# A change to a kernel

A Trainium2 kernel in raw Bass for eight cores. Each change is traced through the code before it is run; then its result is given, and at the end why.

## The inputs

From the reference program:

~~~python
D_MODEL = 2048
BATCH = 2
SEQ = 4096
DEPTH = 1
DEC_BATCH = 4
DEC_SEQ = 2048
MIX_WIDTH = D_MODEL
ATTN_WIDTH = MIX_WIDTH // 2
FOURIER_WIDTH = MIX_WIDTH - ATTN_WIDTH
HEAD_DIM = 128
N_HEADS = ATTN_WIDTH // HEAD_DIM
N_FOURIER_GROUPS = 4
FOURIER_GROUP_DIM = FOURIER_WIDTH // N_FOURIER_GROUPS
ROPE_THETA = 500000.0
ROPE_DIM = HEAD_DIM // 4
DILATED_PATTERNS = ((128, 1), (512, 4), (2048, 16))
QUERY_BLOCK = 128
RMS_EPS = 1e-6
IN_WIDTH = 4 * ATTN_WIDTH + 2 * FOURIER_WIDTH
def setup_inputs(seed: int = 0) -> dict:
    key = jax.random.key(seed)
    ks = jax.random.split(key, 8)
    nrm = jax.random.normal
    f32 = jnp.float32
    return {
        'x_prompt': nrm(ks[0], (BATCH, SEQ, D_MODEL), f32),
        'x_sample': nrm(ks[1], (DEC_BATCH, DEC_SEQ, D_MODEL), f32),
        'rms_gain': 1.0 + 0.02 * nrm(ks[2], (DEPTH, D_MODEL), f32),
        'w_in': nrm(ks[3], (DEPTH, D_MODEL, IN_WIDTH), f32) * (D_MODEL ** -0.5),
        'q_norm_gain': 1.0 + 0.02 * nrm(ks[4], (DEPTH, HEAD_DIM), f32),
        'k_norm_gain': 1.0 + 0.02 * nrm(ks[5], (DEPTH, HEAD_DIM), f32),
        'w_fourier': nrm(ks[6], (DEPTH, N_FOURIER_GROUPS, FOURIER_GROUP_DIM, FOURIER_GROUP_DIM), f32) * (FOURIER_GROUP_DIM ** -0.5),
        'w_out': nrm(ks[7], (DEPTH, MIX_WIDTH, D_MODEL), f32) * (MIX_WIDTH ** -0.5),
    }
~~~

## The kernel

This version passes the check below. Parts that the changes do not touch are left out, as marked.

~~~python
import math
from contextlib import ExitStack
import numpy as np
import ml_dtypes
import concourse.bass as bass
import concourse.mybir as mybir
from concourse.bass_utils import run_bass_kernel_spmd
F32 = mybir.dt.float32
BF16 = mybir.dt.bfloat16
AF = mybir.ActivationFunctionType
ALU = mybir.AluOpType
NT = 2048
DM = 2048
EPS = 1e-6
ATT_SCALE = 128 ** -0.5
BF = ml_dtypes.bfloat16
NXQ = 6
NW = 5
NA = 4
NS = 3
NO = 5
NP = 4
NX = 4
# ... lines 24 to 39 stand in the diff
        self.kind, self.idx, _ = UNITS[unit]
        self.where, self.b = where, b
        self.own = where == "own"
        self.sub = sub
        self.head = 2 * self.idx + sub
# ... lines 45 to 55 stand in the diff
    for n, it in enumerate(items):
        it.n = n
        it.first = it.unit not in seen
        seen.add(it.unit)
        if it.kind == "u" and it.own:
            n_dve += 1
            it.freed = ("dve", n_dve)
        else:
            it.ot = n_ot % NO
            n_ot += 1
            it.ot_before = ot_stores[it.ot]
            ot_stores[it.ot] += 2 if (it.kind in "kv" and not it.own) else 1
            if it.qk:
                it.q = n_qk
                n_qk += 1
                n_dve += 1
                it.freed = ("dve", n_dve)
            else:
                n_act += 1
                it.freed = ("act", n_act)
# ... lines 76 to 84 stand in the diff
    if it.own and it.sub == 0 and it.b == 3:
        if it.kind == "u" and it.idx >= 1:
            return it.idx - 1
        if it.kind == "gf" and it.idx == 2:
            return 3
    return None
def last_item(unit):
    return max(it.n for it in ITEMS if it.unit == unit)
def last_of_block(block):
    return max(it.n for it in ITEMS if it.where == "oth" and BLOCK0["oth"] + it.b == block)
VBASE = {1: 0, 4: 17, 16: 37}
N_BLOCKS = 24
N_GROUPS = 12
MASK_ROW = "LLLLabRRRRLabababR"
def score_blocks():
# ... lines 100 to 102 left out
    for g, (d, residues, j0) in enumerate(groups):
        nq = 16 // d
        for parity in range(2):
            pieces, kinds = [], ""
            for n, r in enumerate(residues):
                js = range(j0, j0 + 4) if d < 16 else [0]
                for i in range(nq + 1):
# ... lines 110 to 115 left out
                    pieces.append(dict(d=d, first_key=r + d * t0, q0=q0, c0=c0, ncol=128 * len(mine),
                                       v=VBASE[d] + r * (nq + 1) + i))
                    kinds += "".join("L" if i == 0 else "R" if i == nq else "b" if j == i else "a" for j in mine)
            blocks.append(dict(group=g, d=d, r=residues[0], parity=parity, pieces=pieces,
# ... lines 120 to 129 left out
SLICES = [(1, 2, 16, 16), (1025, 2, 16, 16), (0, 4, 0, 8), (2, 4, 8, 8)]
NG = 4
def build(debug=False):
    nc = bass.Bass("TRN2", target_bir_lowering=False)
    def D(name, shape, dt, kind="ExternalInput"):
        return nc.dram_tensor(name, shape, dt, kind=kind).ap()
    x_own = D("x_own", [NT, DM], F32)
    x_t = D("x_t", [N_XB, 4, 128, 2048], F32)
# ... lines 138 to 147 left out
    rope_d = D("rope", [2, 32, 1024 + NT], F32)
    masks_d = D("masks", [128, 128 * len(MASK_ROW)], BF16)
    dft_d = D("dft", [128, 48, 512], BF16)
    csm_d = D("csm", [128, 4, 2, 256], BF16)
    sgn_d = D("sgn", [128, 4], F32)
    y = D("y", [NT, DM], F32, kind="ExternalOutput")
    KS = D("KS", [8, 128, 4096], BF16, kind="Internal")
    VS = D("VS", [8, 128, 4096], BF16, kind="Internal")
    QS = D("QS", [8, 128, NT], BF16, kind="Internal")
    GAS = D("GAS", [8, 128, NT], BF16, kind="Internal")
    GFS = D("GFS", [8, 128, NT], BF16, kind="Internal")
    UOS = D("UOS", [8, 128, NT], BF16, kind="Internal")
    US = D("US", [32, 128, 1024], BF16, kind="Internal")
    with ExitStack() as st:
        sem = lambda name: st.enter_context(nc.semaphore(name))
        def SB(stack, name, shape, dt):
            return stack.enter_context(nc.sbuf_tensor("sb_" + name, shape, dt))
        def PS(stack, name, shape, dt):
            return stack.enter_context(nc.psum_tensor("ps_" + name, shape, dt))
        def SBn(stack, name, n, shape, dt):
            return [SB(stack, "%s%d" % (name, i), shape, dt) for i in range(n)]
        def PSn(stack, name, n, shape, dt):
            return [PS(stack, "%s%d" % (name, i), shape, dt) for i in range(n)]
        ident = SB(st, "ident", [128, 128], BF16)
        ones = SB(st, "ones", [128, 128], BF16)
        pswap = SB(st, "pswap", [128, 128], BF16)
        qg_t = SB(st, "qg_t", [128, 1], F32)
        kg_t = SB(st, "kg_t", [128, 1], F32)
        sgn = SB(st, "sgn", [128, 4], F32)
        with ExitStack() as sA:
            hTa = SB(sA, "hTa", [128, 16, NT], BF16)
            wbf = SBn(sA, "wbf", NW, [128, 16, 256], BF16)
            ot = SBn(sA, "ot", NO, [128, 512], BF16)
            with ExitStack() as s2:
                hTb = SB(s2, "hTb", [128, 16, 1024], BF16)
                with ExitStack() as s3:
                    xq = SBn(s3, "xq", NXQ, [128, 4, 512], F32)
                    sqb = SBn(s3, "sqb", 2, [128, 2, 512], F32)
                    xacc = SBn(s3, "xacc", 2, [128, 512], F32)
                    onesf = SB(s3, "onesf", [128, 128], F32)
                    g16 = SB(s3, "g16", [128, 16], F32)
                    rstd = SBn(s3, "rstd", 2, [128, 512], F32)
                with ExitStack() as s3:
                    cosT = SB(s3, "cosT", [32, 1024 + NT], F32)
                    sinT = SB(s3, "sinT", [32, 1024 + NT], F32)
                    sq = SBn(s3, "sq", NS, [128, 512], BF16)
                    rs = SBn(s3, "rs", NS, [128, 512], F32)
                    t1 = SBn(s3, "t1_", NS, [32, 512], F32)
# ... lines 196 to 209 stand in the diff
            with ExitStack() as s2:
                pacc = PSn(s2, "pacc", NA, [128, 512], F32)
                pss = PSn(s2, "pss", 2, [128, 512], F32)
                ppq = PSn(s2, "ppq", 2, [128, 512], F32)
                pg = [pss[0], pss[1], ppq[0], ppq[1]]
        with ExitStack() as sM:
# ... lines 216 to 228 stand in the diff
                mk = SB(s2, "mk", [128, 128 * len(MASK_ROW)], BF16)
                psc = PSn(s2, "psc", 2, [128, 512], F32)
                pnum = PSn(s2, "pnum", 2, [128, 512], F32)
# ... lines 232 to 242 stand in the diff
                    yo = SBn(s2, "yo", NX, [128, 512], F32)
                    py = PSn(s2, "py", 4, [128, 512], F32)
        d_c = sem("d_c")
        d_xq = [sem("d_xq%d" % i) for i in range(NXQ)]
        d_w = [sem("d_w%d" % i) for i in range(NW)]
        d_rope = sem("d_rope")
        d_uo = [sem("d_uo%d" % i) for i in range(2)]
        d_ot = [sem("d_ot%d" % i) for i in range(NO)]
        d_ug = [sem("d_ug%d" % i) for i in range(NG)]
        d_mk = sem("d_mk")
        d_hv = [sem("d_hv%d" % i) for i in range(2)]
        d_hk = [sem("d_hk%d" % i) for i in range(2)]
        d_hq = [sem("d_hq%d" % i) for i in range(2)]
        d_ga = sem("d_ga")
        d_TB = [sem("d_TB%d" % i) for i in range(2)]
        d_ur = [sem("d_ur%d" % i) for i in range(4)]
# ... lines 259 to 271 left out
        s_acc = sem("s_acc")
# ... lines 273 to 289 left out
        s_pv = sem("s_pv")
# ... lines 291 to 317 left out
        def tokens(it):
            return norm_dest(BLOCK0[it.where] + it.b)
        def sp_load_x(h, block, quarter):
            n = 4 * block + quarter
            if n >= NXQ:
                h.wait_ge(s_h, n - NXQ + 1)
            h.dma_start(out=xq[n % NXQ][:], in_=x_t[block, quarter].rearrange("p (c t) -> p c t", c=4)
                        ).then_inc(d_xq[n % NXQ], 16)
# ... lines 326 to 329 left out
        def sp_store_group(h, g):
            for k in range(16):
                n = 16 * g + k
                h.wait_ge(s_ug, n + 1)
                h.dma_start(out=US[2 * k:2 * k + 2, :, 256 * g:256 * g + 256].rearrange("t p c -> p t c"),
                            in_=ug[n % NG][:]).then_inc(d_ug[n % NG], 16)
        def sp_store_block(h, it):
            tsl = slice(512 * it.b, 512 * it.b + 512)
            if it.qk:
# ... lines 339 to 344 left out
            elif it.kind == "ga":
                h.dma_start(out=GAS[it.head, :, tsl], in_=src).then_inc(d_ot[it.ot], 16)
            elif it.kind == "gf":
                h.dma_start(out=GFS[it.head, :, tsl], in_=src).then_inc(d_ot[it.ot], 16)
            elif it.kind == "u":
                h.dma_start(out=UOS[it.head, :, tsl], in_=src).then_inc(d_ot[it.ot], 16)
            else:
                T = KS if it.kind == "k" else VS
                if it.own:
                    at = 1024 + 512 * it.b
                    h.dma_start(out=T[it.head, :, at:at + 512], in_=src).then_inc(d_ot[it.ot], 16)
                else:
                    h.dma_start(out=T[it.head, :, tsl], in_=src).then_inc(d_ot[it.ot], 16)
                    at = 3072 + 512 * it.b
# ... lines 359 to 383 stand in the diff
                    if not it.qk and not (it.own and it.kind == "u"):
                        sp_store_block(h, it)
                    g = group_after(it)
                    if g is not None:
                        sp_store_group(h, g)
                if n >= 2 and ITEMS[n - 2].qk:
                    sp_store_block(h, ITEMS[n - 2])
        def sp_load_head(h, hd):
            sl = hd % 2
            if hd >= 2:
                h.wait_ge(s_vt, N_VT * (hd - 1))
                h.wait_ge(s_sc, N_BLOCKS * (hd - 1))
                h.wait_ge(s_q16, hd - 1)
            h.dma_start(out=vT[sl][:], in_=VS[hd]).then_inc(d_hv[sl], 16)
            h.dma_start(out=kT[sl][:], in_=KS[hd]).then_inc(d_hk[sl], 16)
            h.dma_start(out=qT[sl][:], in_=QS[hd]).then_inc(d_hq[sl], 16)
        def sp_load_TB(h, i):
            first, step, tile, n = SLICES[i]
            if i >= 2:
                h.wait_ge(s_po, 8 * (i - 1))
            at = {16: 16 * i, 8: 16 * i - 8 * (i - 2)}[n]
# ... lines 405 to 411 stand in the diff
            h.dma_start(out=ident[:], in_=ident_d).then_inc(d_c, 16)
            h.dma_start(out=ones[:], in_=ones_d).then_inc(d_c, 16)
            h.dma_start(out=pswap[:], in_=pswap_d).then_inc(d_c, 16)
            h.dma_start(out=qg_t[:], in_=qg).then_inc(d_c, 16)
            h.dma_start(out=kg_t[:], in_=kg).then_inc(d_c, 16)
# ... lines 417 to 422 stand in the diff
            h.wait_ge(s_acc, len(ITEMS))
            h.wait_ge(s_rot, N_QK)
            h.wait_ge(s_evD, N_EV["dve"])
            h.wait_ge(s_evA, N_EV["act"])
            for o in range(NO):
                h.wait_ge(d_ot[o], 16 * OT_STORES[o])
            for k in range(NG):
                h.wait_ge(d_ug[k], 16 * 64 // NG)
            h.wait_ge(s_fq, 8)
            h.dma_start(out=mk[:], in_=masks_d).then_inc(d_mk, 16)
            sp_load_head(h, 0)
            h.dma_start(out=gaT[:], in_=GAS[0]).then_inc(d_ga, 16)
            for hd in range(8):
                if hd + 1 < 8:
# ... lines 437 to 450 stand in the diff
            sp_load_TB(h, 2)
            sp_load_TB(h, 3)
            h.wait_ge(s_mixF, 32)
            for n in range(64 + 1):
                if n < 64:
                    g, t = n // 16, n % 16
                    if n >= NX:
                        h.wait_ge(s_yo, n - NX + 1)
                    h.dma_start(out=xr[n % NX][:],
                                in_=x_own[128 * t:128 * t + 128, 512 * g:512 * g + 512]).then_inc(d_xr[n % NX], 16)
                if n >= 1:
                    g, t = (n - 1) // 16, (n - 1) % 16
                    h.wait_ge(s_yo, n)
# ... lines 464 to 467 left out
        def pool_load_unit(h, u):
            if u >= NW:
                h.wait_ge(s_acc, last_item(u - NW) + 1)
            kind, i, _ = UNITS[u]
            h.dma_start(out=wbf[u % NW][:], in_=w_in[W_COL[kind] + i].rearrange("p (c n) -> p c n", c=16)
                        ).then_inc(d_w[u % NW], 16)
        def pool_x_sum(h, m):
            block, k = m // 8, m % 8
            if k == 0:
                return
            h.wait_ge(s_xh, m + 1)
            if k >= 2:
                h.wait_ge(s_xa, 7 * block + k - 1)
            h.tensor_tensor(out=xacc[block % 2][:], in0=xacc[block % 2][:], in1=sqb[m % 2][:, 0, :],
                            op=ALU.add).then_inc(s_xa, 1)
        def pool_rotate(h, it):
            p = it.q % NS
            at = 512 * it.b + (1024 if it.own else 0)
            tsl = slice(at, at + 512)
            h.wait_ge(s_evD, it.freed[1])
            h.wait_ge(d_rope, 32)
            h.tensor_tensor(out=t1[p][:], in0=ot[it.ot][0:32, :], in1=cosT[:, tsl], op=ALU.mult).then_inc(s_t1, 1)
            h.wait_ge(s_t1, it.q + 1)
            h.wait_ge(s_t2, it.q + 1)
            h.tensor_tensor(out=ot[it.ot][0:32, :], in0=t1[p][:], in1=t2[p][:], op=ALU.add).then_inc(s_rot, 1)
        def pool_fold_odd(h, ct):
            f = fg[ct % 2]
            h.wait_ge(s_fs, ct + 1)
            if ct >= 2:
                h.wait_ge(s_g, 16 * (ct // 2))
            h.tensor_tensor(out=f[:, 2049:3072], in0=ud[:, 1:1024], in1=ud[:, 2047:1024:-1], op=ALU.add)
# ... lines 499 to 504 stand in the diff
                pool_load_unit(h, u)
            for m in range(8):
# ... lines 507 to 524 stand in the diff
                        h.memset(fg[ck][:, 512:513], 0.0)
                        h.memset(fx[ck][:], 0.0).then_inc(s_z, 1)
                if n >= 2 and ITEMS[n - 2].qk:
                    pool_rotate(h, ITEMS[n - 2])
                if n < len(ITEMS) and ITEMS[n].own and ITEMS[n].kind == "u" and ITEMS[n].b == 3:
                    pool_fold_odd(h, ITEMS[n].head)
            h.wait_ge(s_acc, len(ITEMS))
            h.wait_ge(s_evD, N_EV["dve"])
            h.wait_ge(s_evA, N_EV["act"])
            for o in range(NO):
                h.wait_ge(d_ot[o], 16 * OT_STORES[o])
            for k in range(NG):
                h.wait_ge(d_ug[k], 16 * 64 // NG)
            h.wait_ge(s_fq, 8)
            for hd in range(8 + 1):
                if hd < 8:
                    h.wait_ge(d_hq[hd % 2], 16 * (hd // 2 + 1))
                    if hd >= 1:
                        h.wait_ge(s_sc, N_BLOCKS * hd - 8)
                    h.tensor_copy(out=q4[:].rearrange("p (r m) -> p r m", r=4),
                                  in_=qT[hd % 2][:].rearrange("p (m r) -> p r m", r=4)).then_inc(s_q4, 1)
                    if hd >= 1:
                        h.wait_ge(s_sc, N_BLOCKS * hd)
                    h.tensor_copy(out=q16[:].rearrange("p (r m) -> p r m", r=16),
                                  in_=qT[hd % 2][:].rearrange("p (m r) -> p r m", r=16)).then_inc(s_q16, 1)
# ... lines 550 to 555 left out
            h.wait_ge(s_pv, 8 * N_BLOCKS)
            for g in range(4):
                if g == 2:
                    h.wait_ge(s_mixF, 32)
                wt = wo01 if g < 2 else wo23
# ... lines 561 to 565 left out
        def pe_x_sum(h, block):
            h.wait_ge(s_xa, 7 * block + 7)
            if block >= 2:
                h.wait_ge(s_xl, block - 1)
            h.matmul(pss[block % 2][:], lhsT=onesf[:], rhs=xacc[block % 2][:], start=True, stop=True).then_inc(s_sum, 1)
# ... lines 571 to 576 left out
        def pe_item(h, it):
            a = it.n % NA
            sl = it.unit % NW
            if it.first:
                h.wait_ge(d_w[sl], 16 * (it.unit // NW + 1))
# ... lines 582 to 584 left out
            block = BLOCK0[it.where] + it.b
            for c in range(16):
                if c % 4 == 0:
                    h.wait_ge(s_h, 4 * block + c // 4 + 1)
                m = h.matmul(pacc[a][:], lhsT=wbf[sl][:, c, 128 * it.sub:128 * it.sub + 128], rhs=src[:, c, :],
                             start=c == 0, stop=c == 15)
                if c == 15:
                    m.then_inc(s_acc, 1)
        def pe_maps(h):
# ... lines 594 to 597 left out
            for k, (g, s, ck) in enumerate(GM_PIECES):
                if k >= 4:
                    h.wait_ge(s_Gm, k - 3)
                for ek in range(2):
                    m = h.matmul(pg[k % 4][:, 0:256], lhsT=csm[:, s, ek, 128 * ck:128 * ck + 128],
                                 rhs=wfb[:, g, ek, :], start=ek == 0, stop=ek == 1)
                    if ek == 1:
                        m.then_inc(s_gm, 1)
        def pe_group(h, g):
# ... lines 607 to 610 left out
            for k in range(16):
# ... lines 612 to 614 left out
                for half in range(2):
                    tile = 2 * k + half
                    parts = [(fg[ck][:, 128 * tile:128 * tile + 128], ROW_SET[tile], ck) for ck in range(2)]
                    if tile in PADDED:
                        parts += [(fx[ck][:, PADDED[tile], :], 0, ck) for ck in range(2)]
                    for j, (rows, s, ck) in enumerate(parts):
                        m = h.matmul(pg[n % 4][:, 256 * half:256 * half + 256], lhsT=rows, rhs=Gm[:, g, s, ck, :],
                                     start=j == 0, stop=j == len(parts) - 1)
                m.then_inc(s_g, 1)
        def pe_proj(h):
            pe_x_sum(h, 0)
            for n in range(len(ITEMS) + 2):
                if n < len(ITEMS):
                    it = ITEMS[n]
# ... lines 629 to 636 stand in the diff
                if n >= 1 and n - 1 < len(ITEMS) and ITEMS[n - 1].qk:
                    q = ITEMS[n - 1].q
                    h.wait_ge(s_sq, q + 1)
                    if q >= 2:
                        h.wait_ge(s_ln, q - 1)
                    else:
                        h.wait_ge(s_xl, N_XB)
                    h.matmul(pss[q % 2][:], lhsT=ones[:], rhs=sq[q % NS][:], start=True, stop=True).then_inc(s_pss, 1)
                if n >= 2 and ITEMS[n - 2].qk:
                    it = ITEMS[n - 2]
                    q = it.q
                    h.wait_ge(s_evD, it.freed[1])
                    if q >= 2:
                        h.wait_ge(s_t2, q - 1)
                    h.matmul(ppq[q % 2][:], lhsT=pswap[:], rhs=ot[it.ot][:], start=True, stop=True).then_inc(s_ppq, 1)
        def pe_vtrans(h, hd, g):
# ... lines 653 to 662 left out
            for j, (vi, k0, d) in enumerate(VT_GROUPS[g]):
                m = h.transpose(out=pvt[n % 2][:, j, :], in_=vT[sl][:, k0:k0 + 127 * d + 1:d], identity=ident[:])
                if j == len(VT_GROUPS[g]) - 1:
                    m.then_inc(s_vt, 1)
        def pe_scores(h, hd, b):
            sl = hd % 2
            n = N_BLOCKS * hd + b
# ... lines 670 to 679 left out
            q = {1: qT[sl], 4: q4, 16: q16}[block["d"]]
            h.matmul(psc[n % 2][:], lhsT=ident[:], rhs=mk[:, block["mask"]:block["mask"] + 512], start=True, stop=False)
            for k, p in enumerate(block["pieces"]):
                d, k0, q0, c0, ncol = p["d"], p["first_key"], p["q0"], p["c0"], p["ncol"]
                last = k == len(block["pieces"]) - 1
                m = h.matmul(psc[n % 2][:, c0:c0 + ncol], lhsT=kT[sl][:, k0:k0 + 127 * d + 1:d],
# ... lines 686 to 698 left out
        def pe_values(h, hd, b):
            n = N_BLOCKS * hd + b
# ... lines 701 to 708 left out
            for k, p in enumerate(block["pieces"]):
                cols = slice(p["c0"], p["c0"] + p["ncol"])
                h.matmul(pnum[bank][:, cols], lhsT=Vd[hd % 2][:, p["v"], :], rhs=PT[n % NP][:, cols],
                         start=not odd and k == 0, stop=odd and k == len(block["pieces"]) - 1)
            h.matmul(pden[bank][:], lhsT=ones[:], rhs=PT[n % NP][:], start=not odd, stop=odd).then_inc(s_pv, 1)
        def pe_program(h):
            h.wait_ge(d_c, 128)
            pe_proj(h)
            h.wait_ge(d_mk, 16)
            for g in range(N_VT):
                pe_vtrans(h, 0, g)
            for n in range(8 * N_BLOCKS + 2):
                if n < 8 * N_BLOCKS:
                    hd, b = n // N_BLOCKS, n % N_BLOCKS
                    pe_scores(h, hd, b)
                    if hd + 1 < 8 and b in VT_AFTER:
                        pe_vtrans(h, hd + 1, VT_AFTER[b])
                if n >= 2:
                    pe_values(h, (n - 2) // N_BLOCKS, (n - 2) % N_BLOCKS)
            h.wait_ge(s_aN, 8 * N_GROUPS)
# ... lines 729 to 734 stand in the diff
                        h.wait_ge(s_mixF, n - 7)
                    for k in range(k_tiles):
                        if e == 0 and i == 0 and k % 8 == 0:
# ... lines 738 to 744 stand in the diff
            h.wait_ge(s_mixF, 32)
            for n in range(64):
                g, t = n // 16, n % 16
                wt = wo01 if g < 2 else wo23
                l0 = 512 * (g % 2)
                if t == 0:
                    h.wait_ge(d_wo[g], 32)
                if n >= 4:
                    h.wait_ge(s_yo, n - 3)
                for c in range(16):
                    m = h.matmul(py[n % 4][:], lhsT=mixT[:, c, 128 * t:128 * t + 128], rhs=wt[:, c, l0:l0 + 512],
                                 start=c == 0, stop=c == 15)
                    if c == 15:
                        m.then_inc(s_py, 1)
        def act_x_square(h, m):
            n = m // 2
            h.wait_ge(d_xq[n % NXQ], 16 * (n // NXQ + 1))
            if m >= 2:
                block, k = (m - 2) // 8, (m - 2) % 8
                if k == 0:
                    h.wait_ge(s_xh, m - 1)
                else:
                    h.wait_ge(s_xa, 7 * block + k)
            h.activation(out=sqb[m % 2][:], in_=xq[n % NXQ][:, 2 * (m % 2):2 * (m % 2) + 2, :],
                         func=AF.Square).then_inc(s_xs, 1)
        def act_x_root(h, block):
            h.wait_ge(s_sum, block + 1)
            if block >= 2:
                h.wait_ge(s_h, 4 * (block - 1))
            h.activation(out=rstd[block % 2][:], in_=pss[block % 2][:], func=AF.Ln, scale=1.0 / DM,
                         bias=EPS).then_inc(s_xl, 1)
            h.wait_ge(s_xl, block + 1)
            h.activation(out=rstd[block % 2][:], in_=rstd[block % 2][:], func=AF.Exp, scale=-0.5).then_inc(s_xr, 1)
        def act_group(h, g):
            for k in range(16):
                n = 16 * g + k
                h.wait_ge(s_g, n + 1)
                if n >= NG:
                    h.wait_ge(d_ug[n % NG], 16 * (n // NG))
                h.copy(out=ug[n % NG][:], in_=pg[n % 4][:].rearrange("p (t c) -> p t c", t=2)).then_inc(s_ug, 1)
        def act_proj(h):
            for m in range(8):
                act_x_square(h, m)
            act_x_root(h, 0)
            for n in range(len(ITEMS) + 1):
# ... lines 790 to 798 stand in the diff
                        for k, (g, s, ck) in enumerate(GM_PIECES):
                            h.wait_ge(s_gm, k + 1)
                            h.copy(out=Gm[:, g, s, ck, :], in_=pg[k % 4][:, 0:256]).then_inc(s_Gm, 1)
                    h.wait_ge(s_acc, n + 1)
                    if it.qk:
                        if it.q >= NS:
                            h.wait_ge(s_pss, it.q - NS + 1)
                        h.activation(out=sq[it.q % NS][:], in_=pacc[a][:], func=AF.Square).then_inc(s_sq, 1)
                    elif not (it.own and it.kind == "u"):
                        if it.ot_before:
                            h.wait_ge(d_ot[it.ot], 16 * it.ot_before)
                        if it.kind in "vu":
# ... lines 811 to 818 stand in the diff
                if n >= 1 and ITEMS[n - 1].qk:
                    q = ITEMS[n - 1].q
                    h.wait_ge(s_pss, q + 1)
                    if q >= NS:
                        h.wait_ge(s_evD, QK_FREED[q - NS])
                    h.activation(out=rs[q % NS][:], in_=pss[q % 2][:], func=AF.Ln, scale=1.0 / 128,
                                 bias=EPS).then_inc(s_ln, 1)
                    h.wait_ge(s_ln, q + 1)
                    h.activation(out=rs[q % NS][:], in_=rs[q % NS][:], func=AF.Exp, scale=-0.5).then_inc(s_rs, 1)
        def act_vd(h, hd, g):
            n = N_VT * hd + g
            h.wait_ge(s_vt, n + 1)
            if hd >= 2:
                h.wait_ge(s_pv, N_BLOCKS * (hd - 1))
            k = len(VT_GROUPS[g])
            h.copy(out=Vd[hd % 2][:, 8 * g:8 * g + k, :], in_=pvt[n % 2][:, 0:k, :]).then_inc(s_vdA, 1)
        def act_program(h):
# ... lines 836 to 838 left out
            for n in range(8 * N_BLOCKS + 5):
                hd, b = n // N_BLOCKS, n % N_BLOCKS
                if n < 8 * N_BLOCKS:
                    h.wait_ge(s_sc, n + 1)
                    if n >= NP:
                        h.wait_ge(s_pv, n - NP + 1)
                    h.activation(out=PT[n % NP][:], in_=psc[n % 2][:], func=AF.Exp, scale=ATT_SCALE).then_inc(s_pt, 1)
                    if hd + 1 < 8 and VT_AFTER.get(b, 1) % 2 == 0:
                        act_vd(h, hd + 1, VT_AFTER[b])
                if 2 <= n < 8 * N_BLOCKS + 2:
                    hd, b = (n - 2) // N_BLOCKS, (n - 2) % N_BLOCKS
                    block = BLOCKS[b]
                    if block["d"] == 1 and block["parity"] == 1:
                        group = block["group"]
                        h.wait_ge(s_pv, N_BLOCKS * hd + b + 1)
# ... lines 854 to 857 left out
                if n >= N_BLOCKS + 4 and (n - 4) % N_BLOCKS == 0:
                    hd = (n - 4) // N_BLOCKS - 1
# ... lines 860 to 863 left out
        def dve_x_pair(h, m):
            block, k = m // 8, m % 8
            h.wait_ge(s_xs, m + 1)
            if k == 0 and block >= 2:
                h.wait_ge(s_sum, block - 1)
            out = xacc[block % 2][:] if k == 0 else sqb[m % 2][:, 0, :]
            h.tensor_tensor(out=out, in0=sqb[m % 2][:, 0, :], in1=sqb[m % 2][:, 1, :], op=ALU.add).then_inc(s_xh, 1)
        def dve_x_norm(h, block):
            h.wait_ge(s_xr, block + 1)
            if block >= 6:
                h.wait_ge(s_acc, last_of_block(block - 2) + 1)
            to = norm_dest(block)
            for c in range(16):
                n = 4 * block + c // 4
                if c % 4 == 0:
                    h.wait_ge(d_xq[n % NXQ], 16 * (n // NXQ + 1))
                m = h.scalar_tensor_tensor(out=to[:, c, :], in0=xq[n % NXQ][:, c % 4, :], scalar=g16[:, c:c + 1],
                                           in1=rstd[block % 2][:], op0=ALU.mult, op1=ALU.mult)
                if c % 4 == 3:
                    m.then_inc(s_h, 1)
        def dve_fold(h, it):
            ct, blk = it.head, slice(512 * it.b, 512 * it.b + 512)
            h.wait_ge(s_acc, it.n + 1)
# ... lines 887 to 918 left out
            h.tensor_tensor(out=f[:, 513:1024], in0=us[:, 2047:1536:-1], in1=us[:, 1025:1536], op=ALU.subtract)
            h.scalar_tensor_tensor(out=f[:, 1537:2048], in0=us[:, 1025:1536], scalar=minus_e,
                                   in1=us[:, 2047:1536:-1], op0=ALU.mult, op1=ALU.add)
            h.tensor_scalar(out=f[:, 1536:1537], in0=us[:, 1536:1537], scalar1=own_half, scalar2=None, op0=ALU.mult)
            h.tensor_copy(out=x[:, 0, 0:1], in_=fp[:, 512:513])
            h.tensor_scalar(out=x[:, 1, 0:1], in0=fp[:, 512:513], scalar1=other_half, scalar2=None,
                            op0=ALU.mult).then_inc(s_fe, 1)
            h.wait_ge(s_p0, 2 * ct + 1)
            h.scalar_tensor_tensor(out=f[:, 2048:2049], in0=ud[:, 0:1], scalar=other_half, in1=p0[:],
                                   op0=ALU.mult, op1=ALU.add).then_inc(s_p0, 1)
        def dve_proj(h):
            for m in range(8):
                dve_x_pair(h, m)
# ... lines 932 to 942 stand in the diff
                    it = ITEMS[n - 1]
                    h.wait_ge(s_rs, it.q + 1)
                    if it.ot_before:
                        h.wait_ge(d_ot[it.ot], 16 * it.ot_before)
                    h.scalar_tensor_tensor(out=ot[it.ot][:], in0=pacc[it.n % NA][:],
                                           scalar=(qg_t if it.kind == "q" else kg_t)[:], in1=rs[it.q % NS][:],
                                           op0=ALU.mult, op1=ALU.mult).then_inc(s_evD, 1)
                if n >= 2 and ITEMS[n - 2].qk:
                    it = ITEMS[n - 2]
                    at = 512 * it.b + (1024 if it.own else 0)
                    tsl = slice(at, at + 512)
                    h.wait_ge(s_ppq, it.q + 1)
                    h.wait_ge(d_rope, 32)
# ... lines 956 to 959 left out
        def dve_vd(h, hd, g):
            n = N_VT * hd + g
            h.wait_ge(s_vt, n + 1)
            if hd >= 2:
                h.wait_ge(s_pv, N_BLOCKS * (hd - 1))
            h.tensor_copy(out=Vd[hd % 2][:, 8 * g:8 * g + 8, :], in_=pvt[n % 2][:, 0:8, :]).then_inc(s_vdD, 1)
        def dve_group(h, hd, b):
# ... lines 967 to 969 left out
            h.wait_ge(s_pv, N_BLOCKS * hd + b + 1)
# ... lines 971 to 992 left out
        def dve_program(h):
# ... lines 994 to 996 left out
            for n in range(8 * N_BLOCKS + 6):
                hd, b = n // N_BLOCKS, n % N_BLOCKS
                if hd + 1 < 8 and VT_AFTER.get(b, 0) % 2 == 1:
                    dve_vd(h, hd + 1, VT_AFTER[b])
                if 2 <= n < 8 * N_BLOCKS + 2 and BLOCKS[(n - 2) % N_BLOCKS]["parity"] == 1:
                    dve_group(h, (n - 2) // N_BLOCKS, (n - 2) % N_BLOCKS)
                if n >= N_BLOCKS + 5 and (n - 5) % N_BLOCKS == 0:
                    hd = (n - 5) // N_BLOCKS - 1
# ... lines 1005 to 1009 left out
            for i, (col, step, tile, k_tiles) in enumerate(SLICES):
                for e in range(8):
                    n = 8 * i + e
                    h.wait_ge(s_po, n + 1)
                    mix = mixT[:, 8 + e, col:min(col + 512 * step, NT):step]
                    h.tensor_tensor(out=mix, in0=po[n % 8][:], in1=mix, op=ALU.mult).then_inc(s_mixF, 1)
# ... lines 1016 to 1028 left out
def _blocks_by_feature(x):
    x = x.reshape(N_XB, 512, 4, 4, 128).transpose(0, 2, 4, 3, 1)
    return np.ascontiguousarray(x).reshape(N_XB, 4, 128, 2048)
# ... lines 1032 to 1040 left out
def _dft_tables(kind):
    N = 2048 if kind == "S" else 4096
    first = 2048 if kind == "B" else 0
# ... lines 1044 to 1047 left out
    for col, step, tile, k_tiles in SLICES:
        k = first + col + step * np.arange(512, dtype=np.int64)
# ... lines 1050 to 1059 left out
        out.append(np.concatenate([a, b]).reshape(k_tiles, 128, 512))
    return np.ascontiguousarray(np.concatenate(out).transpose(1, 0, 2)).astype(BF)
def _csm_table(kind):
    S = 2048 if kind == "S" else 4096
# ... lines 1064 to 1071 left out
def _sgn_table(kind):
    e = 1.0 if kind == "S" else -1.0
    own = 0.0 if kind == "S" else 1.0
    return np.tile(np.array([[e, -e, own, 1.0 - own]], dtype=np.float32), (128, 1))
# ... lines 1076 to 1091 left out
def _consts(kind):
    if kind not in _CONST_CACHE:
        _CONST_CACHE[kind] = dict(dft=_dft_tables(kind), csm=_csm_table(kind), masks=_masks(kind),
                                  sgn=_sgn_table(kind))
    return _CONST_CACHE[kind]
def make_in_maps(x_prompt, x_sample, rms_gain, w_in, q_norm_gain, k_norm_gain, w_fourier, w_out):
# ... lines 1098 to 1113 left out
    zeros = np.zeros((NT, DM), dtype=np.float32)
    in_maps = []
    for c in range(8):
        if c < 4:
# ... lines 1118 to 1123 left out
            pos_own = 2048 * half + np.arange(NT)
            pos_halo = h0 + np.arange(1024)
        else:
# ... lines 1127 to 1129 left out
            pos_own = np.arange(NT)
# ... lines 1131 to 1133 left out
        m.update(
            x_own=np.ascontiguousarray(xo), x_t=_blocks_by_feature(np.concatenate([xo, xt, xh], axis=0)),
            rope=_rope_tables(np.concatenate([pos_halo, pos_own])),
            masks=cst["masks"], dft=cst["dft"], csm=cst["csm"], sgn=cst["sgn"],
        )
        in_maps.append(m)
# ... lines 1140 to 1151 left out
~~~

## The check

Each version is built for the chip and then run in the instruction-level simulator with its race detector on. The run must end, and the outputs must be finite and agree with the reference within bounds. A version can fail by a data race, a semaphore race, a deadlock, NaN or inf, wrong values, a read of memory that it has not written, or a refusal by the build. The simulator fills memory that was never written with NaN and refuses most reads of bytes that still belong to an earlier tile.

## Change 1, to the kernel above

~~~diff
--- before.py
+++ after.py
@@ -24,16 +24,23 @@
 N_XB = 10
 BLOCK0 = {"own": 0, "oth": 4, "halo": 8}
 UNITS = ([("v", i, ("own",)) for i in range(4)]
+         + [("ga", i, ("own",)) for i in range(4)]
          + [("u", i, ("oth",)) for i in range(4)]
-         + [("ga", i, ("own",)) for i in range(4)]
+         + [("gf", i, ("own",)) for i in range(2)]
+         + [("q", i, ("own",)) for i in range(4)]
          + [("k", i, ("halo", "own")) for i in range(4)]
          + [("v", i, ("halo",)) for i in range(4)]
-         + [("q", i, ("own",)) for i in range(4)]
-         + [("gf", i, ("own",)) for i in range(2)]
          + [("u", i, ("own",)) for i in range(4)]
          + [("gf", i, ("own",)) for i in range(2, 4)])
 W_COL = {"q": 0, "k": 4, "v": 8, "ga": 12, "u": 16, "gf": 20}
 N_TOKEN_BLOCKS = {"own": 4, "oth": 4, "halo": 2}
+X_FROM = {1: 0, 2: 8, 3: 16, 4: 34, 5: 46, 6: 66, 7: 74, 8: 96, 9: 104}
+X_SQUARES = {X_FROM[b] + i: 8 * b + 2 * i for b in X_FROM for i in range(4)}
+X_ROOT = {X_FROM[b] + 4: b for b in X_FROM}
+X_LOADS = {0: [(1, 2), (1, 3), (2, 0), (2, 1)], 8: [(2, 2), (2, 3), (3, 0), (3, 1)],
+           16: [(3, 2), (3, 3), (4, 0), (4, 1)], 24: [(4, 2), (4, 3), (5, 0), (5, 1)], 40: [(5, 2), (5, 3)],
+           42: [(6, 0), (6, 1)], 54: [(6, 2), (6, 3)], 56: [(7, 0), (7, 1)], 76: [(7, 2), (7, 3)],
+           78: [(8, 0), (8, 1)], 84: [(8, 2), (8, 3)], 86: [(9, 0), (9, 1)], 103: [(9, 2), (9, 3)]}
 class Item:
     def __init__(self, unit, sub, where, b):
         self.unit = unit
@@ -45,11 +52,13 @@
         self.qk = self.kind in ("q", "k")
 def make_items():
     items = []
-    for first in (0, 4):
-        items += [Item(u, sub, UNITS[u][2][0], b) for b in range(4) for u in range(first, first + 4) for sub in range(2)]
-    for u in range(8, len(UNITS)):
-        items += [Item(u, sub, where, b) for sub in range(2) for where in UNITS[u][2]
-                  for b in range(N_TOKEN_BLOCKS[where])]
+    for u, (kind, i, wheres) in enumerate(UNITS):
+        if u < 4 or wheres == ("oth",):
+            if i == 0:
+                items += [Item(u + j, sub, wheres[0], b) for b in range(4) for j in range(4) for sub in range(2)]
+        else:
+            items += [Item(u, sub, where, b) for sub in range(2) for where in wheres
+                      for b in range(N_TOKEN_BLOCKS[where])]
     n_act = n_dve = n_qk = n_ot = 0
     ot_stores = [0] * NO
     seen = set()
@@ -76,9 +85,8 @@
     return items, ot_stores, {"act": n_act, "dve": n_dve}
 ITEMS, OT_STORES, N_EV = make_items()
 N_QK = sum(it.qk for it in ITEMS)
-N_STREAM = 8 * (N_XB - 1)
 FIRST_QK = min(it.n for it in ITEMS if it.qk)
-FIRST_GF = min(it.n for it in ITEMS if it.kind == "gf")
+AFTER_QK = max(it.n for it in ITEMS if it.qk) + 5
 FIRST_U_OWN = min(it.n for it in ITEMS if it.kind == "u" and it.own)
 QK_FREED = [it.freed[1] for it in ITEMS if it.qk]
 def group_after(it):
@@ -196,14 +204,14 @@
                     t2 = SBn(s3, "t2_", NS, [32, 512], F32)
             with ExitStack() as s2:
                 with ExitStack() as s3:
-                    csm = SB(s3, "csm", [128, 4, 2, 256], BF16)
-                    wfb = SB(s3, "wfb", [128, 4, 2, 256], BF16)
                     us = SB(s3, "us", [128, NT + 4], F32)
                     uo = SBn(s3, "uo", 2, [128, NT], BF16)
                     ud = SB(s3, "ud", [128, NT + 4], F32)
                     fp = SB(s3, "fp", [128, 1028], F32)
                     p0 = SB(s3, "p0", [128, 1], F32)
                     fg = SBn(s3, "fg", 2, [128, 4096], BF16)
+                    csm = SB(s3, "csm", [128, 4, 2, 256], BF16)
+                    wfb = SB(s3, "wfb", [128, 4, 2, 256], BF16)
                     fx = SBn(s3, "fx", 2, [128, 2, 128], BF16)
                     ug = SBn(s3, "ug", NG, [128, 2, 256], BF16)
                     Gm = SB(s3, "Gm", [128, 4, 4, 2, 256], BF16)
@@ -216,13 +224,15 @@
             mixT = SB(sM, "mixT", [128, 16, NT], BF16)
             TB0 = SB(sM, "TB0", [128, 16, 512], BF16)
             with ExitStack() as s2:
-                qT = SBn(s2, "qT", 2, [128, NT], BF16)
-                kT = SBn(s2, "kT", 2, [128, 4096], BF16)
-                vT = SBn(s2, "vT", 2, [128, 4096], BF16)
+                qT, kT, vT, Vd = [], [], [], []
+                for i in range(2):
+                    qT.append(SB(s2, "qT%d" % i, [128, NT], BF16))
+                    kT.append(SB(s2, "kT%d" % i, [128, 4096], BF16))
+                    vT.append(SB(s2, "vT%d" % i, [128, 4096], BF16))
+                    Vd.append(SB(s2, "Vd%d" % i, [128, 69, 128], BF16))
                 gaT = SB(s2, "gaT", [128, NT], BF16)
                 q4 = SB(s2, "q4", [128, NT], BF16)
                 q16 = SB(s2, "q16", [128, NT], BF16)
-                Vd = SBn(s2, "Vd", 2, [128, 69, 128], BF16)
                 PT = SBn(s2, "PT", NP, [128, 512], BF16)
                 accN = SBn(s2, "accN", 2, [128, NT], F32)
                 accD = SBn(s2, "accD", 2, [128, NT], F32)
@@ -232,11 +242,15 @@
                 pden = PSn(s2, "pden", 2, [128, 512], F32)
                 pvt = PSn(s2, "pvt", 2, [128, 8, 128], BF16)
             with ExitStack() as sCD:
-                wo01 = SB(sCD, "wo01", [128, 16, 1024], BF16)
                 with ExitStack() as s2:
-                    ur = SB(s2, "ur", [128, 32, 1024], BF16)
+                    urO = SB(s2, "urO", [128, 16, 1024], BF16)
+                    urE = SB(s2, "urE", [128, 16, 1024], BF16)
+                    po = PSn(s2, "po", 8, [128, 512], F32)
+                with ExitStack() as s2:
+                    SB(s2, "over_urO", [128, 16, 1024], BF16)
+                    SB(s2, "over_urE", [128, 16, 1024], BF16)
                     TB = [TB0, SB(s2, "TB1", [128, 16, 512], BF16)]
-                    po = PSn(s2, "po", 8, [128, 512], F32)
+                    wo01 = SB(s2, "wo01", [128, 16, 1024], BF16)
                 with ExitStack() as s2:
                     wo23 = SB(s2, "wo23", [128, 16, 1024], BF16)
                     xr = SBn(s2, "xr", NX, [128, 512], F32)
@@ -359,25 +373,20 @@
                     h.dma_start(out=T[it.head, :, at:at + 512], in_=src).then_inc(d_ot[it.ot], 16)
         def sp_proj(h):
             for n in range(len(ITEMS) + 2):
-                if n < N_STREAM - 8 and n % 8 == 0:
-                    sp_load_x(h, n // 8 + 1, 2)
-                    sp_load_x(h, n // 8 + 1, 3)
-                    sp_load_x(h, n // 8 + 2, 0)
-                    sp_load_x(h, n // 8 + 2, 1)
-                if n == N_STREAM - 8:
-                    sp_load_x(h, N_XB - 1, 2)
-                    sp_load_x(h, N_XB - 1, 3)
+                for block, quarter in X_LOADS.get(n, []):
+                    sp_load_x(h, block, quarter)
                 if n == FIRST_QK:
                     h.wait_ge(s_h, 4 * N_XB)
                     h.dma_start(out=cosT[:], in_=rope_d[0]).then_inc(d_rope, 16)
                     h.dma_start(out=sinT[:], in_=rope_d[1]).then_inc(d_rope, 16)
-                if n == FIRST_GF + 4:
+                if n == AFTER_QK:
                     h.wait_ge(s_rot, N_QK)
                     h.dma_start(out=csm[:], in_=csm_d).then_inc(d_csm, 16)
                 if n < len(ITEMS):
                     it = ITEMS[n]
                     if it.own and it.kind == "u" and it.b == 0:
                         if it.head == 0:
+                            h.wait_ge(s_acc, FIRST_U_OWN)
                             sp_load_uo(h, 0)
                         if it.head + 1 < 8:
                             sp_load_uo(h, it.head + 1)
@@ -405,7 +414,8 @@
             h.dma_start(out=TB[i % 2][:, 0:n, :], in_=dft_d[:, at:at + n, :]).then_inc(d_TB[i % 2], 16)
         def sp_load_ur(h, q):
             at = (16 + 8 * q) % 32
-            h.dma_start(out=ur[:, at:at + 8, :], in_=US[at:at + 8].rearrange("t p c -> p t c")).then_inc(d_ur[q], 16)
+            to = (urO if q < 2 else urE)[:, at % 16:at % 16 + 8, :]
+            h.dma_start(out=to, in_=US[at:at + 8].rearrange("t p c -> p t c")).then_inc(d_ur[q], 16)
         def sp_program(h):
             for quarter in range(4):
                 sp_load_x(h, 0, quarter)
@@ -417,6 +427,7 @@
             h.dma_start(out=sgn[:], in_=sgn_d).then_inc(d_c, 16)
             h.dma_start(out=onesf[:], in_=onesf_d).then_inc(d_c, 16)
             h.dma_start(out=g16[:], in_=rms_g).then_inc(d_c, 16)
+            h.wait_ge(d_w[0], 16)
             sp_load_x(h, 1, 0)
             sp_load_x(h, 1, 1)
             sp_proj(h)
@@ -437,14 +448,15 @@
                     sp_load_head(h, hd + 1)
                 if hd == 7:
                     sp_load_TB(h, 0)
+                    h.wait_ge(s_pv, 7 * N_BLOCKS)
+                    sp_load_ur(h, 0)
+                    sp_load_ur(h, 1)
                     h.dma_start(out=mixT[:, 8:16, :], in_=GFS.rearrange("c p k -> p c k")).then_inc(d_mf, 16)
                 if hd >= 1:
                     h.wait_ge(s_mixA, hd)
                     h.dma_start(out=gaT[:], in_=GAS[hd]).then_inc(d_ga, 16)
             h.wait_ge(s_mixA, 8)
             h.wait_ge(s_pv, 8 * N_BLOCKS)
-            sp_load_ur(h, 0)
-            sp_load_ur(h, 1)
             sp_load_TB(h, 1)
             sp_load_ur(h, 2)
             sp_load_ur(h, 3)
@@ -499,6 +511,7 @@
             h.tensor_tensor(out=f[:, 3072:4096], in0=ud[:, 0:1024], in1=ud[:, 2048:1024:-1],
                             op=ALU.subtract).then_inc(s_fq, 1)
         def pool_program(h):
+            h.wait_ge(d_xq[2], 16)
             pool_load_unit(h, 0)
             h.wait_ge(d_xq[3], 16)
             for u in range(1, 4):
@@ -507,18 +520,20 @@
                 pool_x_sum(h, m)
             loaded = 4
             for n in range(len(ITEMS) + 2):
-                if n < N_STREAM and n % 8 < 4:
-                    pool_x_sum(h, 8 * (n // 8 + 1) + 2 * (n % 8))
-                    pool_x_sum(h, 8 * (n // 8 + 1) + 2 * (n % 8) + 1)
-                if n == 4:
+                if n in X_SQUARES:
+                    pool_x_sum(h, X_SQUARES[n])
+                    pool_x_sum(h, X_SQUARES[n] + 1)
+                if n == 12:
                     pool_load_unit(h, loaded)
                     loaded += 1
                 if n < len(ITEMS) and n == last_item(ITEMS[n].unit) and loaded < len(UNITS):
                     pool_load_unit(h, loaded)
                     loaded += 1
-                if n == FIRST_GF + 4:
+                if n == AFTER_QK:
                     h.wait_ge(s_rot, N_QK)
                     h.dma_start(out=wfb[:], in_=w_f.rearrange("g (c p) e -> p g c e", p=128)).then_inc(d_wf, 16)
+                if n == FIRST_U_OWN:
+                    h.wait_ge(s_acc, FIRST_U_OWN)
                     h.memset(us[:, NT:NT + 1], 0.0)
                     h.memset(ud[:, NT:NT + 1], 0.0)
                     for ck in range(2):
@@ -629,8 +644,8 @@
                     if n == FIRST_U_OWN:
                         pe_maps(h)
                     pe_item(h, it)
-                    if n < N_STREAM and n % 8 == 4:
-                        pe_x_sum(h, n // 8 + 1)
+                    if n in X_ROOT:
+                        pe_x_sum(h, X_ROOT[n])
                     g = group_after(it)
                     if g is not None:
                         pe_group(h, g)
@@ -729,6 +744,7 @@
             h.wait_ge(s_aD, 8 * 8)
             for i, (col, step, tile, k_tiles) in enumerate(SLICES):
                 h.wait_ge(d_TB[i % 2], 16 * (i // 2 + 1))
+                rows = urO if tile == 16 else urE
                 for e in range(8):
                     n = 8 * i + e
                     if n >= 8:
@@ -738,7 +754,7 @@
                             h.wait_ge(d_ur[k // 8], 16)
                         if e == 0 and i >= 2 and k == 0:
                             h.wait_ge(d_ur[i], 16)
-                        m = h.matmul(po[n % 8][:], lhsT=ur[:, tile + k, 128 * e:128 * e + 128], rhs=TB[i % 2][:, k, :],
+                        m = h.matmul(po[n % 8][:], lhsT=rows[:, (tile + k) % 16, 128 * e:128 * e + 128], rhs=TB[i % 2][:, k, :],
                                      start=k == 0, stop=k == k_tiles - 1)
                         if k == k_tiles - 1:
                             m.then_inc(s_po, 1)
@@ -790,9 +806,9 @@
                 if n < len(ITEMS):
                     it = ITEMS[n]
                     a = n % NA
-                    if n < N_STREAM and n % 8 < 4:
-                        act_x_square(h, 8 * (n // 8 + 1) + 2 * (n % 8))
-                        act_x_square(h, 8 * (n // 8 + 1) + 2 * (n % 8) + 1)
+                    if n in X_SQUARES:
+                        act_x_square(h, X_SQUARES[n])
+                        act_x_square(h, X_SQUARES[n] + 1)
                     if n == FIRST_QK:
                         h.wait_ge(s_h, 4 * N_XB)
                     if n == FIRST_U_OWN:
@@ -811,8 +827,8 @@
                             h.copy(out=ot[it.ot][:], in_=pacc[a][:]).then_inc(s_evA, 1)
                         else:
                             h.activation(out=ot[it.ot][:], in_=pacc[a][:], func=AF.Silu).then_inc(s_evA, 1)
-                    if n < N_STREAM and n % 8 == 4:
-                        act_x_root(h, n // 8 + 1)
+                    if n in X_ROOT:
+                        act_x_root(h, X_ROOT[n])
                     g = group_after(it)
                     if g is not None:
                         act_group(h, g)
@@ -932,11 +948,11 @@
             h.wait_ge(d_c, 128)
             dve_x_norm(h, 0)
             for n in range(len(ITEMS) + 2):
-                if n < N_STREAM and n % 8 < 4:
-                    dve_x_pair(h, 8 * (n // 8 + 1) + 2 * (n % 8))
-                    dve_x_pair(h, 8 * (n // 8 + 1) + 2 * (n % 8) + 1)
-                if n < N_STREAM and n % 8 == 4:
-                    dve_x_norm(h, n // 8 + 1)
+                if n in X_SQUARES:
+                    dve_x_pair(h, X_SQUARES[n])
+                    dve_x_pair(h, X_SQUARES[n] + 1)
+                if n in X_ROOT:
+                    dve_x_norm(h, X_ROOT[n])
                 if n < len(ITEMS) and ITEMS[n].own and ITEMS[n].kind == "u":
                     dve_fold(h, ITEMS[n])
                 if n >= 1 and n - 1 < len(ITEMS) and ITEMS[n - 1].qk:
~~~

### Trace

1. The hunks, in order.
 - `UNITS` is reordered. `X_FROM`, `X_SQUARES`, `X_ROOT` and `X_LOADS` replace the `n % 8` schedule (`xq`, `sqb`, `xacc`, `rstd`, `s_h`).
 - `make_items` groups units 0–3 and the "oth" units; `AFTER_QK` replaces `FIRST_GF + 4`.
 - `csm` and `wfb` move behind `fg`.
 - `qT`, `kT`, `vT`, `Vd` are interleaved per slot.
 - `ur` becomes `urO` and `urE`; `TB1` and `wo01` move behind them.
 - SP: load tables, a `s_acc` wait before `sp_load_uo(h, 0)`, a `d_w[0]` wait, and an early `sp_load_ur` after `s_pv` 168.
 - Pool: a `d_xq[2]` wait, unit 4 at n == 12, memsets at `FIRST_U_OWN`.
 - PE, ACT and DVE follow the new tables; PE picks `rows`.

2. Items: v own 0–31, ga 32–63, u oth 64–95, gf 96–111, q 112–143, k 144–191, v halo 192–207, u own 208–239, gf 240–255. So FIRST_QK = 112, AFTER_QK = 196, FIRST_U_OWN = 208. `X_SQUARES` runs m = 8..79 once each, in order; roots fall at 4, 12, 20, 38, 50, 70, 78, 100, 108.

3. Does DVE deadlock where norms wait on PE? Block 6 at n = 70 waits `s_acc` ≥ last_of_block(4)+1 = 72. PE item 71 uses block 4 and needs only ACT to evacuate item 67; ACT's root at 70 waits `s_sum` 7 and `s_h` 20, both earlier. Block 7 at 78 waits 80, likewise. Block 6 is first used at item 80. Blocks 8 and 9 wait 88 and 96 from n = 100 and 108. No cycle.

4. `X_LOADS` against `s_h`, n − 5. At 0: chunks 6–9 wait up to 4 (block 0, normalised before the loop). At 24: up to 16 (block 3, root at 20). At 40 and 42: 17–20 (block 4, 38). At 54 and 56: 21–24 (block 5, 50). At 76 and 78: 25–28 (block 6, 70). At 84 and 86: 29–32 (block 7, 78). At 103: 33, 34 (block 8, 100). ACT at 76 squares chunk 30, loaded by SP at 76; beyond the `s_h` count above, SP needs only item 75 stored. All close.

5. Weight loads. Unit 4 goes at 12; then each unit's last item loads the next, waiting for `last_item(u - NW) + 1`: unit 5 at 25 waits 26, unit 8 at 31, units 9–11 at 39, 47, 55, all before item 64. The start waits: Pool waits `d_xq[2]`, SP has issued chunks 0–3 before waiting `d_w[0]`. No cycle. The next increment of `d_w[0]` is unit 5's, after `s_acc` 26, which itself needs x loads issued after SP's wait. No ambiguity.

6. Does loading `csm` at 196 overwrite live `hTb`? `hTb` takes 32768 bytes. `us` 8208, `uo` 8192, `ud` 8208, `fp` 4112, `p0` at least 4, `fg` 16384: `csm` starts at about 45108, past `hTb`, inside `sinT`. Both DMAs wait `s_rot` ≥ N_QK, after the last rope reads. `us`, `ud`, `fg` memsets wait `s_acc` 208, after the last halo read; `uo` has the same wait; `dve_fold` waits at least 209, after `pe_maps`. This closes.

7. Attention layout, relative to `mixT`. `mixT` [0, 65536), `TB0` to 81920, slot 0 (4096 + 8192 + 8192 + 17664) to 120064, slot 1 to 158208, `gaT` to 162304, `q4` to 166400, `q16` to 170496, `PT` to 174592, `accN` to 190976, `accD` to 207360, `mk` to 211968. Base tensors add about 800 bytes, reaching about 212770, within about 208 KiB; the sum is unchanged from before.

8. `urO` is [81920, 114688), inside slot 0. Head 7 uses slot 1. `h.wait_ge(s_pv, 7 * N_BLOCKS)` means head 6's values are done, hence its scores, transposes, `Vd` copies and the `q4`/`q16` reads they depend on. SP's wait precedes `gaT` for head 7 only, which head 6's values do not need. `urE` [114688, 147456) and `TB1` [147456, 163840) load after `s_mixA` 8 and `s_pv` 192. Indexing: `at % 16` gives 0, 8 for each half, and `(tile + k) % 16` reads the same rows, behind `d_ur`. Correct.

9. `wo01`: after `over_urO`, `over_urE` and `TB1` it lies at [163840, 196608). It used to sit at [81920, 114688), over q/k/v buffers. It now covers part of `q4`, all of `q16` and `PT`, both `accN` buffers and most of `accD[0]`. Head 7's `accN[1]` is [182784, 190976). Who guards the load? Pool prints `h.wait_ge(s_pv, 8 * N_BLOCKS)` and then the g loop, whose next printed wait is `s_mixF` only for g == 2.

10. Is `accN[1]` finished at `s_pv` 192? No: `dve_group` itself starts with `h.wait_ge(s_pv, N_BLOCKS * hd + b + 1)`; for hd = 7, b = 23 this is the same 192, and the accumulation into head 7's sums follows it. The normalisation and gating that end in `s_mixA` 8 come later still (ACT at n = 196, DVE at n = 197). SP, for its own reuse, waits `s_mixA` 8 as well as `s_pv` 192; Pool's printed code does not.

11. Could Pool's own order supply the missing edge? Its `range(8 + 1)` loop probably does head 7's last step in left-out lines 550–555, after waiting on DVE. Even then a Pool instruction that reads `accN[1]` is followed by a DMA issued on Pool's queue. The Trainium skill's GPSIMD page states that completion gates only what waits on the instruction's semaphore and does not hold back the next Pool instruction. This kernel's Pool code waits on its own `s_rot` before loading `wfb`. `s_pv` 192 is raised by PE and says nothing about that final read.

12. Lines 561–565 are left out and could hold a wait. At the old address `wo01` needed only `s_pv`, and the changed code adds nothing there.

13. Remaining places: `wo23` [81920, 114688) and `xr`, `yo` to 131072 load or write after `s_mixF` 32, when `urO` and `urE` are spent. `po` takes all eight banks after PE waits `s_aN` and `s_aD`.

14. The projection reorder and the early `urO` load hold. The weak access is the `wo01` DMA over `accN[1]`, guarded by `s_pv` instead of `s_mixA` 8. The forecast is a data race in SBUF between that DMA and head 7's final accumulator accesses; the remaining doubt lies in the unseen Pool lines.

Verdict before the run: it fails with a data race (chance of passing: 27 in 100).

### Result

The version passed the check. It also gave the right result on a Trainium2 chip.

## Why change 1 passed

A near version read memory that it had not written, or went out of bounds:

~~~text
RuntimeError: Attempt to read data for sbuf tensor sb_hTb (id: 23) accessed memory that's potentially conflicting with
  - sb_csm (line 172, 
~~~

From that version to this one:

~~~diff
--- before.py
+++ after.py
@@ -205,6 +205,4 @@
             with ExitStack() as s2:
                 with ExitStack() as s3:
-                    csm = SB(s3, "csm", [128, 4, 2, 256], BF16)
-                    wfb = SB(s3, "wfb", [128, 4, 2, 256], BF16)
                     us = SB(s3, "us", [128, NT + 4], F32)
                     uo = SBn(s3, "uo", 2, [128, NT], BF16)
@@ -213,4 +211,6 @@
                     p0 = SB(s3, "p0", [128, 1], F32)
                     fg = SBn(s3, "fg", 2, [128, 4096], BF16)
+                    csm = SB(s3, "csm", [128, 4, 2, 256], BF16)
+                    wfb = SB(s3, "wfb", [128, 4, 2, 256], BF16)
                     fx = SBn(s3, "fx", 2, [128, 2, 128], BF16)
                     ug = SBn(s3, "ug", NG, [128, 2, 256], BF16)
@@ -387,4 +387,5 @@
                     if it.own and it.kind == "u" and it.b == 0:
                         if it.head == 0:
+                            h.wait_ge(s_acc, FIRST_U_OWN)
                             sp_load_uo(h, 0)
                         if it.head + 1 < 8:
@@ -532,4 +533,6 @@
                     h.wait_ge(s_rot, N_QK)
                     h.dma_start(out=wfb[:], in_=w_f.rearrange("g (c p) e -> p g c e", p=128)).then_inc(d_wf, 16)
+                if n == FIRST_U_OWN:
+                    h.wait_ge(s_acc, FIRST_U_OWN)
                     h.memset(us[:, NT:NT + 1], 0.0)
                     h.memset(ud[:, NT:NT + 1], 0.0)
~~~

The place most open to breaking is the DMA into `csm` at `AFTER_QK`. Items 192–207 are now the halo values, so `AFTER_QK` is 191 + 5 = 196. `h.wait_ge(s_rot, N_QK)` therefore no longer implies that PE has finished with `hTb`. In the kernel before the change the halo values preceded the q units, so the last rotation came after those reads; that order protected the early address there.

In the near version `csm` stood first in its scope, at bytes 0–4096 of the region where `hTb` holds 0–32768. Its load could land while `pe_item` still read `hTb`. The printed part of the message, which is cut off, names that pair, `sb_hTb` and `sb_csm`.

Now `us`, `uo`, `ud`, `fp`, `p0` and `fg` come first: 8208 + 8192 + 8208 + 4112 + 4 + 16384 = 45108 bytes, before any padding. `csm` and `wfb` then occupy about 45108–53300, inside `sinT` (45056–57344). The rope tables are finished with at the last rotation, which is what the `s_rot` wait covers. The buffers from `us` to the start of `fg` still lie over `hTb`; the other lines of that diff hold the first `uo` load and the memsets until `s_acc` reaches `FIRST_U_OWN`, after the last halo read.

The rule comes from the check's description and the message: most reads of bytes that already belong to another tensor are refused. The addresses and the order come from the code. The version also gave the right result on the chip.

The trace in hindsight. Steps 11, 12 and 14 led the forecast astray; what steps 9 and 10 read from the printed code stands. The overlap of `wo01` with `accN[1]` is real by the printed sizes, and `h.wait_ge(s_pv, 8 * N_BLOCKS)` alone does not cover head 7's last accumulation. What was assumed is that nothing else on Pool orders the load. Step 12 took "the changed code adds nothing there" as evidence, although an existing wait would appear in no diff.

The printed `for hd in range(8 + 1)` has a ninth trip that runs no printed work, so its purpose lies in the omitted part. That supported leaving the point open, not ranking a race first. The pass shows no reported conflict there; which line orders the pair is not printed.

Step 11 also stretched the GPSIMD page: its warning does not show that a wait is missing here.

Step 6 reached the right address for `csm`, but did not say that the `s_rot` wait had stopped covering the halo reads.

To carry over. When work is reordered under an unchanged semaphore wait, list which reads that wait still implies, and check that the buffer it admits overlaps only those. A missing guard should not be inferred from omitted lines merely because the diff does not touch them.
